# A change to a kernel

A Trainium2 kernel in raw Bass. Each change is traced through the code before it is run; then its result is given, and at the end why.

## The inputs

From the reference program:

~~~python
D_MODEL = 1024
BATCH = 1
SEQ = 512
DEPTH = 1
D_MIX = D_MODEL
D_HG = D_MIX // 2
HG_HEAD_DIM = 128
HG_HEADS = D_HG // HG_HEAD_DIM
D_RG = D_MIX - D_HG
RG_BLOCKS = 8
RG_BLOCK_DIM = D_RG // RG_BLOCKS
RG_CONV_W = 4
RG_CONV_LEFT = RG_CONV_W // 2
RG_C = 8.0
D_FF = 2816
CHUNK = 64
EPS = 1e-6
N_MOD = 9
IN_COLS = 5 * D_HG + 2 * D_RG
kernel_name = "hymba_hgrn2_rglru_macaron_adaln"
~~~

The reference program's inputs, by name, type and shape:

~~~text
x: float32 [1, 512, 1024]
c: float32 [1, 1024]
w_ada: float32 [1, 1024, 9216]
b_ada: float32 [1, 9216]
ffn1_norm: float32 [1, 1024]
ffn1_w1: float32 [1, 1024, 2816]
ffn1_w3: float32 [1, 1024, 2816]
ffn1_w2: float32 [1, 2816, 1024]
mix_norm: float32 [1, 1024]
w_in: float32 [1, 1024, 3584]
hg_lb_fwd: float32 [2, 512]
hg_lb_bwd: float32 [2, 512]
hg_out_norm: float32 [1, 128]
rg_conv_w: float32 [1, 4, 512]
rg_conv_b: float32 [1, 512]
rg_wa_fwd: float32 [1, 8, 64, 64]
rg_ba_fwd: float32 [1, 512]
rg_wx_fwd: float32 [1, 8, 64, 64]
rg_bx_fwd: float32 [1, 512]
rg_lam_fwd: float32 [1, 512]
rg_wa_bwd: float32 [1, 8, 64, 64]
rg_ba_bwd: float32 [1, 512]
rg_wx_bwd: float32 [1, 8, 64, 64]
rg_bx_bwd: float32 [1, 512]
rg_lam_bwd: float32 [1, 512]
w_out: float32 [1, 1024, 1024]
ffn2_norm: float32 [1, 1024]
ffn2_w1: float32 [1, 1024, 2816]
ffn2_w3: float32 [1, 1024, 2816]
ffn2_w2: float32 [1, 2816, 1024]
final_norm: float32 [1024]
~~~

## The kernel

This version passes the check below. Parts that the changes do not touch are left out, as marked.

~~~python
from contextlib import ExitStack
from itertools import islice
import numpy as np
import concourse.bass as bass
from concourse import mybir
F32 = mybir.dt.float32
F32R = mybir.dt.float32r
U8 = mybir.dt.uint8
ALU = mybir.AluOpType
ACT = mybir.ActivationFunctionType
P = 128
HALF = P // 2
T = 512
HT = T // 2
D = 1024
FF = 2816
KD = D // P
KF = FF // P
TC = T // P
HEADS = 4
RT = 4
N_MOD = 9
EPS = 1e-6
UNIT = KD * P
# ... lines 25 to 30 left out
PLAIN = 4
U_FFN1 = 0
U_DOWN1 = U_FFN1 + 2 * PLAIN
U_MIX = U_DOWN1 + KF
N_Z = 28
U_OUT = U_MIX + N_Z
# ... lines 37 to 40 left out
PAIRS = (KF - PLAIN) // 2
# ... lines 42 to 57 left out
DOWN_ROWS, MIX_ROWS = 40, 8
# ... lines 59 to 67 left out
def build(nc, xt, wu, ws, wada, c_rows, vecs_in, bd_in, consts_in, out):
    with ExitStack() as ctx:
        place = [nc.sbuf_base + (-nc.sbuf_base) % 64]
        def at(name, shape, dt, offset):
            n = int(np.prod(shape[1:])) * (1 if dt == U8 else 4)
            return nc.alloc_sbuf_tensor_at(name, shape, dt, offset=offset), offset + (n + 63) // 64 * 64
        def sb(name, shape, dt=F32):
            t, place[0] = at(name, shape, dt, place[0])
            return t
        def on_line(offset, phase):
            return offset + (phase - offset) % LINES
        def sem(name):
            return ctx.enter_context(nc.semaphore(name))
        x = sb("x", [P, KD, T])
        h_at = place[0]
        hhi = sb("hhi", [P, KD, T], F32R)
        hlo = sb("hlo", [P, KD, T], F32R)
# ... lines 85 to 92 left out
        whi, wlo = whiw[0][:, :, 0:UNIT], wlow[0][:, :, 0:UNIT]
        hi4, lo4 = (w[0][:, :, 0:UNIT].rearrange("p u (q n) -> p u q n", q=2) for w in (hi4w, lo4w))
        vecs = sb("vecs", [P, N_VEC])
        ident = sb("ident", [P, P])
        ones = sb("ones", [P, P])
        epst = sb("epst", [P, 1])
        cs32 = sb("cs32", [P, KD, COLUMNS])
        mods = sb("mods", [P, N_MOD * KD])
        scale = sb("scale", [P, 3 * KD])
        gates = sb("gates", [P, 3 * KD])
        rms = sb("rms", [P, TC])
        rinv = sb("rinv", [P, TC])
        tmp = sb("tmp", [P, 2, T])
        small = sb("small", [P, 136])
        sp4, nsp4 = small[:, 0:8], small[:, 8:16]
        lbm, omh = small[:, 16:24], small[:, 24:32]
# ... lines 109 to 114 stand in the diff
        raw2, off = at("raw2", [P, 2, UNIT], F32, off)
        rows, _ = at("rows", [P, 2, T], F32, off)
        sq, _ = at("sq", [P, 4, T], F32, arena + 2 * KF * T * 4)
        outt, _ = at("outt", [P, KD, T], F32, h_at)
        off = arena
        ghi2, _ = at("ghi2", [P, KF, T], F32R, off)
        forms, off = at("forms", [P, 4, 2, KD // 2 * HT], F32R, off + PLAIN * T * 4)
        xs, off = at("xs", [P, 2, T], F32, off)
        sraw_a0, off = at("sraw_a0", [P, 4, T], F32, off)
# ... lines 124 to 129 stand in the diff
        lox, off = at("lox", [P, 3, T], F32R, on_line(off, PHASE + 192))
        sraw_a = (sraw_a0, raw[:].rearrange("p u (q n) -> p (u q) n", q=2))
        sraw_b = (sraw_b0, sraw_b1)
        g2_at = on_line(off, PHASE)
        g2, off = at("g2", [P, KF, T], F32, g2_at)
        glo2, _ = at("glo2", [P, KF, T], F32R, g2_at)
        h32, t_at = at("h32", [P, KD, T], F32, g2_at + PLAIN * T * 4)
# ... lines 137 to 143 left out
        p1c, off = at("p1c", [P, 2, HT], F32, c_at)
        u2, off = at("u2", [P, HT], F32, off)
        u34, off = at("u34", [P, 2, HT], F32, off)
# ... lines 147 to 152 stand in the diff
        vn, off = at("vn", [P, TC, T], F32, off)
        pt, off = at("pt", [P, TC * TC, P], F32, off)
        w3, off = at("w3", [P, 2, 3, T], F32, off)
# ... lines 156 to 161 left out
        tot, off = at("tot", [P, 2, TC], F32, off)
        etot, off = at("etot", [P, 2, 2, TC], F32, off)
        lgend, off = at("lgend", [P, TC], F32, off)
        masks, _ = at("masks", [P, 5, 32], U8, off)
        fine, _ = at("fine", [P, TC, 32], F32, off + 192)
# ... lines 167 to 182 left out
        psum = ctx.enter_context(nc.psum_tensor("psum", [P, 8, T], F32))
        bank = [psum[:, b, :] for b in range(8)]
        def modq(q):
            return bank[6][:, 4 + 4 * q:8 + 4 * q]
# ... lines 187 to 195 stand in the diff
            return sq if n == 2 else sq2
        def half_sums(n, hf):
            return bank[6 + hf][:, 0:2]
        def half_rb(n, hf):
            return bank[6 + hf][:, 0:HT]
        def half_out(n, d, hf):
# ... lines 202 to 209 stand in the diff
            return X_AT[n] + d + 1 + 2 * hf
        def scaled(n, d):
            if n == 2 and d % 3 == 2:
                return csum[:, 0:T]
# ... lines 214 to 227 left out
        hi_done, lo_done, unit_used = sem("hi_done"), sem("lo_done"), sem("unit_used")
        ones_set, cs_done, small_done = sem("ones_set"), sem("cs_done"), sem("small_done")
        ada_added, mod_ready = sem("ada_added"), sem("mod_ready")
        cols_ready = sem("cols_ready")
        c_loaded, csr_loaded, csr_done = sem("c_loaded"), sem("csr_loaded"), sem("csr_done")
        sq_done, sq_added, sq_used = sem("sq_done"), sem("sq_added"), sem("sq_used")
        rms_done, rinv_done = sem("rms_done"), sem("rinv_done")
        rb_done, htmp_done = sem("rb_done"), sem("htmp_done")
        hhi_done, hlo_done = sem("hhi_done"), sem("hlo_done")
        zq_done, gelu_done = sem("zq_done"), sem("gelu_done")
        silu_done, gate_prod, ghi_done, glo_done = sem("silu_done"), sem("gate_prod"), sem("ghi_done"), sem("glo_done")
        half_done, x_part = sem("half_done"), sem("x_part")
# ... lines 240 to 244 left out
        g2hi_done, g2lo_done = sem("g2hi_done"), sem("g2lo_done")
        h32_done, t32_done, fhi_done, flo_done = sem("h32_done"), sem("t32_done"), sem("fhi_done"), sem("flo_done")
        x_ready, out_ready, stored = sem("x_ready"), sem("out_ready"), sem("stored")
# ... lines 248 to 253 stand in the diff
        rg_step, rg_scanned = sem("rg_step"), sem("rg_scanned")
        clamped, k_done, ln_done = sem("clamped"), sem("k_done"), sem("ln_done")
        cum_step, cum_ready, tot_ready, etot_done = sem("cum_step"), sem("cum_ready"), sem("tot_ready"), sem("etot_done")
# ... lines 257 to 265 left out
        def mod(name, i=0, n=1):
            m = MODS.index(name) * KD + i
            return mods[:, m:m + n]
        SHIFT = ("sh1", "sh2", "sh3")
        STEPS = 4 + len(LEVELS)
        COARSE = (3, 4)
        W = 32
# ... lines 273 to 321 left out
        def _(sp_):
# ... lines 323 to 339 left out
            def unit_pair(j):
                for s in range(2):
                    sp_.wait_ge(lo_done, 2 * j + (s - 1))
# ... lines 343 to 352 left out
            for n in range(2):
# ... lines 354 to 356 left out
                if n == 0:
                    sp_.wait_ge(lo_done, 5)
# ... lines 359 to 361 left out
                sp_.wait_ge(lo_done, u_down)
# ... lines 363 to 372 left out
                for d in range(KD):
                    sp_.wait_ge(out_ready, KD * hf + d + 1)
                    sp_.dma_start(out[d * P:(d + 1) * P, cols(hf)], outt[:, d, cols(hf)]).then_inc(stored, 16)
# ... lines 376 to 381 stand in the diff
                    pool.wait_ge(sq_done, SQUARES_AT[n] + 4)
                    nc.gpsimd.tensor_tensor(sq[:, 0:2, :], sq[:, 0:2, :], sq[:, 2:4, :], ALU.add).then_inc(sq_added, 1)
                    pool.wait_ge(sq_added, ADDED_AT[n] + 1)
                    nc.gpsimd.tensor_tensor(sq[:, 0, :], sq[:, 0, :], sq[:, 1, :], ALU.add).then_inc(sq_added, 1)
# ... lines 386 to 395 stand in the diff
                               ).then_inc(sum_loaded[s], 16)
            def long_sums(j, s):
                if not (opens(j) and s == 0):
                    pool.wait_ge(slo_done, 8 * j + (4 * s - 1))
                pool.wait_ge(sum_loaded[s], 16 * j + 16)
                nc.gpsimd.tensor_tensor(xs[:, 0, :], sraw_a[s][:, 2, :], sraw_a[s][:, 0, :], ALU.add).then_inc(xs_done, 1)
                pool.wait_ge(third_loaded[s], 16 * j + 16)
                pool.wait_ge(xs_done, 4 * j + (2 * s + 1))
                nc.gpsimd.tensor_tensor(xs[:, 1, :], xs[:, 0, :], sraw_b[s][:], ALU.add).then_inc(xs_done, 1)
# ... lines 405 to 417 stand in the diff
                    pool.wait_ge(ada_added, r - 3)
                pool.dma_start(ada[r % 4][:], wada[16 + r]).then_inc(ada_loaded[r % 4], 16)
            def down_rows(n):
                pool.wait_ge(slo_done, 4 * GROUPS * (n + 1))
                pool.dma_start(csr[:], c_rows).then_inc(csr_loaded, 16)
                first, behind = (0, DOWN_ROWS) if n == 0 else (DOWN_ROWS + MIX_ROWS, 8 * (N_MOD - 2))
                for r in range(first, behind):
# ... lines 425 to 427 left out
                    if r == 28:
                        add_squares(1, 0)
# ... lines 430 to 432 left out
            pool.wait_ge(unit_used, U_MIX)
            pool.wait_ge(sq_used, USED_AT[2])
# ... lines 435 to 443 left out
            for r in range(DOWN_ROWS, DOWN_ROWS + MIX_ROWS):
                load_row(r)
            for ct in range(RT):
# ... lines 447 to 454 stand in the diff
            add_squares(3, 1)
        @block.scalar
        def _(act):
            def hi(j, slot):
                act.wait_ge(raw_loaded[slot], 16 if isinstance(j, int) and j == 0 else 16 * j)
                if not (isinstance(j, int) and j == 0):
                    act.wait_ge(unit_used, 2 * j + (slot - 1))
                nc.scalar.activation(whi[:, slot, :], raw[:, slot, :], ACT.Copy).then_inc(hi_done, 1)
            def hi_u(u):
                if u < N_UNITS:
# ... lines 465 to 472 stand in the diff
            def root_half(n, hf):
                act.wait_ge(sq_used, USED_AT[n] + 3 + hf)
# ... lines 475 to 481 stand in the diff
                nc.scalar.activation(sq0[:, d, :], x[:, d, :], ACT.Square).then_inc(sq_done, 1)
            def hi_extra(slot):
                act.wait_ge(extra_loaded[slot], 16)
                nc.scalar.activation(whi2[:, slot, :], raw2[:, slot, :], ACT.Copy).then_inc(hi_done, 1)
            def h_copy(n, d):
                nc.scalar.activation(h32[:, d, :], scaled(n, d), ACT.Identity, bias=mod(SHIFT[n], d)).then_inc(h32_done, 1)
            def first_h(d):
                act.wait_ge(block_ready, 2 * (d // 2) + 1)
                act.wait_ge(htmp_done, d + 1)
                nc.scalar.activation(hhi[:, d, :], tmp[:, d % 2, :], ACT.Identity, bias=mod("sh1", d)).then_inc(hhi_done, 1)
            def rows_copy(q):
# ... lines 493 to 495 left out
                nc.scalar.activation(rows[:, q % 2, :], bank[4], ACT.Copy).then_inc(rows_copied, 1)
            def h_upper(n, d, hf=0):
                act.wait_ge(htmp_done, tile_at(n, d, hf))
                at_ = cols(hf) if n == 1 and d < 4 else slice(0, T)
                nc.scalar.activation(hhi[:, d, at_], scaled(n, d)[:, at_], ACT.Identity,
                                     bias=mod(SHIFT[n], d)).then_inc(hhi_done, 1)
            def turn(n, u):
# ... lines 503 to 512 left out
                if n == 1:
                    h_upper(n, 3, 0)
                    hi_u(u + 1)
                root_half(n, 1)
                if n == 1:
                    for d in range(KD):
                        h_upper(n, d, 1)
                        if d == 4:
                            hi_u(u + 2)
            def hi_second(slot):
                act.wait_ge(raw_loaded[slot], 32)
                act.wait_ge(unit_used, slot + 1)
                nc.scalar.activation(whi[:, slot, :], raw[:, slot, :], ACT.Copy).then_inc(hi_done, 1)
            def up_step(n, f, fp, i):
# ... lines 527 to 533 stand in the diff
                elif f:
                    hi_second(0)
                act.wait_ge(unit_used, 2 * j + 1)
                if n or f:
                    act.wait_ge(gate_prod, f + PLAIN * n)
                nc.scalar.activation(silu_of, bank[fp], ACT.Silu).then_inc(silu_done, 1)
                if is_last:
                    group_upper(PAIRS * n, 0, 0)
                    group_upper(PAIRS * n, 0, 1)
                elif not is_early:
                    hi(j + 1, 1)
                elif f:
                    hi_second(1)
                act.wait_ge(gate_prod, f + (PLAIN * n + 1))
                nc.scalar.activation(ghi2[:, f, :], g32_of, ACT.Copy).then_inc(ghi_done, 1)
            def group_upper(j, s, part):
                if opens(j) and s == 0:
                    if part < 2:
                        act.wait_ge(unit_used, DOWN_AT[j // PAIRS] - 1 + part)
                else:
                    act.wait_ge(prod_done, 14 * j + (7 * s - (5, 3, 1, 0)[part]))
                if part == 3:
                    act.wait_ge(third_loaded[s], 16 * j + 16)
                if part < 2:
                    act.wait_ge(sum_loaded[s], 16 * j + 16)
                    src, dst = sraw_a[s][:, 2 * part:2 * part + 2, :], hi4[:, part]
                elif part == 2:
                    act.wait_ge(xs_done, 4 * j + (2 * s + 2))
                    src, dst = xs[:], hix[:, 0:2, :]
                else:
                    src, dst = sraw_b[s][:], hix[:, 2, :]
                nc.scalar.activation(dst, src, ACT.Copy).then_inc(shi_done, 1)
            def first_copy(j, s):
# ... lines 567 to 569 left out
                nc.scalar.activation(p1c[:, s, :], sum_bank(0, s), ACT.Copy).then_inc(p1_copied, 1)
            def group_silu(j):
                act.wait_ge(prod_done, 14 * j + 7)
                if opens(j):
                    act.wait_ge(gate_prod, PLAIN * (j // PAIRS + 1))
                else:
                    act.wait_ge(g2_done, 2 * j)
                nc.scalar.activation(silu2[:, 0:HT], sum_bank(6, 0), ACT.Silu).then_inc(silu2_done, 1)
# ... lines 578 to 603 left out
            def ffn_up(n):
                j0 = PAIRS * n
# ... lines 606 to 683 left out
            def z_post(m):
# ... lines 685 to 692 left out
                src = z_bank(m)
# ... lines 694 to 700 left out
                else:
# ... lines 702 to 704 left out
                    slot = {"f": 0, "q": 1, "b": 2}[what]
                    nc.scalar.activation(w3[:, i % 2, slot, :], src, ACT.Tanh, scale=0.5).then_inc(z_evac, 1)
            def logs(h):
                if h:
                    act.wait_ge(cum_ready, 2 * h)
                for lane in range(2):
                    c = 4 * lane + h
                    act.wait_ge(clamped, 2 * h + lane + 1)
                    nc.scalar.activation(lg[:, 517 * lane:517 * lane + T], w3[:, h % 2, 2 * lane, :], ACT.Ln,
                                         bias=lbm[:, c:c + 1], scale=omh[:, c:c + 1]).then_inc(ln_done, 1)
                for lane in range(2):
# ... lines 716 to 718 left out
                    nc.scalar.activation(k, k, ACT.Identity, bias=omk[:, c:c + 1],
                                         scale=nomh[:, c:c + 1]).then_inc(k_done, 1)
            def gate_post(dr, ct):
# ... lines 722 to 725 left out
                nc.scalar.activation(ra[:, ct, :], bank[gate_bank(dr, ct)], ACT.Tanh, bias=half_b[:, gi:gi + 1],
                                     scale=0.5).then_inc(gate_evac, 1)
                nc.scalar.activation(ri[:, ct, :], bank[gate_bank(dr, ct) + 1], ACT.Tanh, bias=half_b[:, 8 + gi:9 + gi],
                                     scale=0.5).then_inc(gate_evac, 1)
                act.wait_ge(gate_evac, 2 * gi + 1)
                nc.scalar.activation(rt[:, ct, :], ra[:, ct, :], ACT.Tanh, bias=sp4[:, gi:gi + 1],
                                     scale=sp4[:, gi:gi + 1]).then_inc(tanh_done, 1)
# ... lines 733 to 739 left out
            def rg_exp(dr, ct):
                gi = RT * dr + ct
                act.wait_ge(tanh_done, gi + 1)
                nc.scalar.activation(ra[:, ct, :], ra[:, ct, :], ACT.Exp, bias=nsp4[:, gi:gi + 1],
                                     scale=nsp4[:, gi:gi + 1]).then_inc(a_done, 1)
# ... lines 745 to 771 left out
            def decay_far(h):
                act.wait_ge(qk_done, 10 * h + 2)
                act.wait_ge(etot_done, h + 1)
                for i, (e, lane, c, by) in enumerate(((0, 0, 3, 2), (1, 0, 0, 1), (1, 1, 0, 1), (0, 1, 3, 2))):
                    ins = nc.scalar.activation(far[:, i, :], qk[:, e, lane, c * P:(c + 1) * P], ACT.Copy,
                                               scale=etot[:, h % 2, lane, by:by + 1])
                ins.then_inc(far_done, 1)
            def block_copy(h, s):
# ... lines 780 to 782 left out
                src = score_bank(h, s)
# ... lines 784 to 787 left out
                else:
                    p4 = pt[:].rearrange("p (a b) t -> p a b t", a=TC)
                    dst = {1: p4[:, 0:2, 2:4, :], 2: p4[:, 2:4, 0:2, :], 3: pt[:, 0:16:5, :]}[s]
                    src = (src.rearrange("p (b t) -> p b t", b=4) if s == 3
# ... lines 792 to 802 left out
            def o_root(h):
                act.wait_ge(osum_done, h + 1)
                nc.scalar.activation(rms[:], sums(4), ACT.Sqrt, bias=epst[:],
                                     scale=1.0 / P).then_inc(orms_done, 1)
# ... lines 807 to 809 left out
            def y_upper(k):
# ... lines 811 to 815 left out
                src = hr[:, k, :] if k < RT else on[:, k - RT, :]
# ... lines 817 to 839 left out
            for r in range(HEADS):
# ... lines 841 to 849 left out
                for g, steps in enumerate(STEPS_AT[r == 3]):
# ... lines 851 to 891 left out
                    if r == 3:
                        if g and g % 2 == 0:
                            hi_u(U_OUT + g // 2 + 1)
                        if g == 1:
                            y_upper(2)
                            y_upper(3)
                        if g == 2:
                            y_upper(4)
# ... lines 900 to 918 stand in the diff
        def _(dve):
            def lo(j, slot):
                dve.wait_ge(hi_done, 2 * j + (slot + 1))
                nc.vector.tensor_tensor(wlo[:, slot, :], raw[:, slot, :], whi[:, slot, :],
                                        ALU.subtract).then_inc(lo_done, 1)
            def lo_u(u):
                if u < N_UNITS:
                    lo(u // 2, u % 2)
            def ada_row(r):
# ... lines 928 to 930 left out
                if k == 0 and r:
                    dve.wait_ge(mod_ready, r // 8)
                nc.vector.tensor_tensor_reduce(ada[r % 4][:], ada[r % 4][:], csr[:], 1.0, 0.0, ALU.mult, ALU.add,
                                               modt[:, k:k + 1]).then_inc(ada_added, 1)
                if k == 7:
                    j = r // 8 + 2
                    dve.wait_ge(ada_added, r + 1)
                    nc.vector.tensor_tensor(mods[:, 8 * j:8 * j + 8], modt[:],
                                            vecs[:, 8 * j + VEC["b_ada"]:8 * j + VEC["b_ada"] + 8], ALU.add).then_inc(mod_ready, 1)
            def add_first_squares(i):
                dve.wait_ge(sq_done, 4 * i + 4)
                a = 4 * i
                nc.vector.tensor_tensor(sq0[:, a:a + 2, :], sq0[:, a:a + 2, :], sq0[:, a + 2:a + 4, :], ALU.add
                                        ).then_inc(sq_added, 1)
                dve.wait_ge(sq_added, 2 * i + 1)
                nc.vector.tensor_tensor(sq0[:, a, :], sq0[:, a, :], sq0[:, a + 1, :], ALU.add).then_inc(sq_added, 1)
            def rows_add(q):
                dve.wait_ge(rows_done, 2 * q + 2)
                dve.wait_ge(rows_copied, q + 1)
                nc.vector.tensor_tensor(rows[:, q % 2, :], rows[:, q % 2, :], bank[5], ALU.add).then_inc(rows_added, 1)
# ... lines 951 to 957 left out
            def block_columns(q):
                if q == LAST:
                    dve.wait_ge(late_added, 4)
                    src = modt[:, 0:4]
                else:
                    dve.wait_ge(block_summed, q + 1)
                    src = modq(q)
# ... lines 965 to 979 left out
            def first_lower(d):
                dve.wait_ge(hhi_done, d + 1)
                nc.vector.scalar_tensor_tensor(hlo[:, d, :], tmp[:, d % 2, :], mod("sh1", d), hhi[:, d, :], ALU.add,
                                               ALU.subtract).then_inc(hlo_done, 1)
            def lower_extra(slot):
                dve.wait_ge(hi_done, 3 + slot)
                nc.vector.tensor_tensor(wlo2[:, slot, :], raw2[:, slot, :], whi2[:, slot, :], ALU.subtract
                                        ).then_inc(lo_done, 1)
# ... lines 988 to 993 left out
            def h_scaled(n, d, hf=0):
# ... lines 995 to 1000 left out
                elif n != 2 and d >= 2:
                    dve.wait_ge(hlo_done, tile_at(n, d - 2, 1 if d >= 4 else hf))
                by = scale[:, KD * n + d:KD * n + d + 1]
                if n == 2:
                    nc.vector.scalar_tensor_tensor(scaled(n, d), x[:, d, :], by, rb(n), ALU.mult, ALU.mult
                                                   ).then_inc(htmp_done, 1)
                elif d >= 4:
                    two = [t.rearrange("p (h t) -> p h t", h=2) for t in (tmp[:, d % 2, :], x[:, d, :])]
                    nc.vector.scalar_tensor_tensor(two[0], two[1], by, psum[:, 6:8, 0:HT], ALU.mult, ALU.mult
                                                   ).then_inc(htmp_done, 1)
# ... lines 1011 to 1016 stand in the diff
                nc.vector.scalar_tensor_tensor(hlo[:, d, at_], scaled(n, d)[:, at_], mod(SHIFT[n], d), hhi[:, d, at_], ALU.add,
                                               ALU.subtract).then_inc(hlo_done, 1)
            def first_turn(u):
# ... lines 1020 to 1025 left out
                lo_u(u)
# ... lines 1027 to 1034 left out
                lo_u(u + 1)
                for d in range(KD + 1):
                    if d == 6:
                        lo_u(u + 2)
                    if d < KD:
                        h_scaled(1, d, 1)
                    if d:
                        h_lower(1, d - 1, 1)
            def up_step(n, f, fp, i):
# ... lines 1044 to 1051 stand in the diff
                dve.wait_ge(silu_done, f + (PLAIN * n + 1))
                if after_first:
                    dve.wait_ge(glo_done, f + PLAIN * n)
                nc.vector.tensor_tensor(g32_of, silu_of, bank[2 + fp], ALU.mult).then_inc(gate_prod, 1)
                if is_last:
                    group_lower(PAIRS * n, 0, 1)
                elif after_first:
                    lo(j + 1, 1)
                dve.wait_ge(ghi_done, f + (PLAIN * n + 1))
                nc.vector.tensor_tensor(glo2[:, f, :], g32_of, ghi2[:, f, :], ALU.subtract).then_inc(glo_done, 1)
            def update(n, d, src):
                if n == 1:
                    dve.wait_ge(unit_used, U_OUT + max(OUT_BLOCKS.index((KD - 1, d)) // 8 + 1, 5 + (d > 1)))
                else:
                    dve.wait_ge(unit_used, DOWN_AT[n // 2] + HALF_UNITS
                                + (0 if d < 4 else PAIR_UNITS + d - 3))
                nc.vector.scalar_tensor_tensor(x[:, d, :], src, gates[:, KD * n + d:KD * n + d + 1], x[:, d, :],
                                               ALU.mult, ALU.add).then_inc(x_ready, 1)
            def update_part(n, d):
                dve.wait_ge(unit_used, DOWN_AT[n // 2] + HALF_UNITS + PAIR_UNITS)
                nc.vector.scalar_tensor_tensor(x[:, d, :], bank[d - 4], gates[:, KD * n + d:KD * n + d + 1], x[:, d, :],
                                               ALU.mult, ALU.add).then_inc(x_part, 1)
            def update_half(n, d, hf):
                if hf == 0:
                    dve.wait_ge(half_done, n + d - 5)
                else:
                    dve.wait_ge(unit_used, DOWN_AT[n // 2] + HALF_UNITS + PAIR_UNITS + d - 3)
                dve.wait_ge(x_part, n + d - 5)
                nc.vector.scalar_tensor_tensor(x[:, d, cols(hf)], half_out(n + 1, d, hf), gates[:, KD * n + d:KD * n + d + 1],
                                               x[:, d, cols(hf)], ALU.mult, ALU.add).then_inc(x_ready, 1)
            def gate_columns(n):
                dve.wait_ge(mod_ready, (1, 4, 7)[n])
                nc.vector.tensor_scalar(gates[:, KD * n:KD * n + KD], mod(("g1", "g2", "g3")[n], 0, KD), (0.5, 1.0, 0.5)[n], None,
                                        ALU.mult).then_inc(cols_ready, 1)
            def scale_columns(n):
                dve.wait_ge(mod_ready, (3, 6)[n - 1])
# ... lines 1088 to 1120 left out
            def group_lower(j, s, part):
# ... lines 1122 to 1124 left out
                if part < 2:
                    src, up, dst = sraw_a[s][:, 2 * part:2 * part + 2, :], hi4[:, part], lo4[:, part]
                elif part == 2:
                    src, up, dst = xs[:], hix[:, 0:2, :], lox[:, 0:2, :]
                else:
                    src, up, dst = sraw_b[s][:], hix[:, 2, :], lox[:, 2, :]
# ... lines 1131 to 1165 left out
            def token_sum(i, a, b):
                f, t = FORM_ORDER[i]
                dst = t32[:, t, :].rearrange("p (k t) -> p k t", t=HT)
# ... lines 1169 to 1203 left out
            def ffn_up(n):
                j0 = PAIRS * n
# ... lines 1206 to 1297 left out
            def convolve(ct):
                dve.wait_ge(z_evac, ct + 1)
                dve.wait_ge(rxp_zero, 2)
                for j in range(4):
                    tap = vec("conv_w", 4 * j + ct)
                    src = rxp[:, ct, j:j + T]
# ... lines 1304 to 1333 left out
            def z_post(m):
                what, i = Z_UNITS[m]
                lo_u(U_MIX + m + 2)
                if what in "qg":
                    dst = w3[:, i % 2, 1, :] if what == "q" else sg[:, i, :]
# ... lines 1339 to 1407 left out
            def mask_in_block(h, s):
# ... lines 1409 to 1411 left out
                src = score_bank(h, s)[:, 0:TC * W].rearrange("p (b t) -> p b t", b=TC)
# ... lines 1413 to 1435 left out
            def y_lower(k):
                dve.wait_ge(yhi_done, k + 1)
                src = hr[:, k, :] if k < RT else on[:, k - RT, :]
# ... lines 1439 to 1467 left out
            for r in range(HEADS):
# ... lines 1469 to 1543 left out
                else:
                    o_norm(2)
                    lo_u(U_OUT + 4)
            y_lower(6)
            rms_inverse(3, orms_done, orinv_done)
# ... lines 1549 to 1561 stand in the diff
                if d < KD:
# ... lines 1563 to 1568 stand in the diff
                if d == 0:
                    dve.wait_ge(rb_done, ROOTS_AT[3] + hf + 1)
                nc.vector.scalar_tensor_tensor(outt[:, d, cols(hf)], x[:, d, cols(hf)], vec("norm3", d), half_rb(3, hf),
# ... lines 1572 to 1585 left out
        def _(pe):
            def three(dst, slot, col, rhi, rlo, start, stop, up=whi, low=wlo):
                a, b = up[:, slot, col:col + P], low[:, slot, col:col + P]
                nc.tensor.matmul(dst, a, rhi, start=start, stop=False)
                nc.tensor.matmul(dst, a, rlo, start=False, stop=False)
# ... lines 1591 to 1606 stand in the diff
                for s in range(2):
                    pe.wait_ge(lo_done, 2 * j + (s + 1))
                    if not (isinstance(f, int) and f < 2) or n:
                        pe.wait_ge((silu_done, gate_prod)[s], f + (PLAIN * n - 1))
                    for k in range(KD):
                        ins = three(bank[2 * s + fp], s, k * P, hhi[:, k, :], hlo[:, k, :], k == 0, k == KD - 1)
                    ins.then_inc(unit_used, 1)
            def down_unit(n, half, slot, rhs, first, last, wait_for):
                wait_for()
                for t in range(2):
                    rhi, rlo = rhs(t)
                    for d in range(4):
                        ins = three(bank[(4, 0)[half] + d], slot, (4 * t + d) * P, rhi, rlo, first and t == 0,
                                    last and t == 1 and (half == 0 or d >= 2))
                ins.then_inc(unit_used, 1)
            def rhs_of(n, k):
                return lambda t: tuple(g[:, bass.ds(k + t, 1), :].rearrange("p a t -> p (a t)") for g in (ghi2, glo2))
            def product(j, s, i):
                first = opens(j)
                if i == 0:
                    if not first:
                        pe.wait_ge((silu2_done, g2_done)[s], 2 * j - 1)
                    elif s:
                        pe.wait_ge(gate_prod, PLAIN * (j // PAIRS + 1))
# ... lines 1631 to 1638 left out
                if i == 4 and first and s == 0:
                    pe.wait_ge(gate_prod, PLAIN * (j // PAIRS + 1))
# ... lines 1641 to 1644 left out
                dst = sum_bank(i, s)
# ... lines 1646 to 1663 left out
            def ffn_down(n):
                u0 = DOWN_AT[n]
                behind = PAIRS * (n + 1)
# ... lines 1667 to 1677 left out
                def wait_second():
                    pe.wait_ge(lo_done, u + 1)
                    pe.wait_ge(g2_done, 2 * behind)
                down_unit(n, 1, u % 2, rhs_of(n, 0), True, False, wait_second)
                with pe.Fori(0, (PAIR_UNITS - 3) // 2) as i:
                    for s in range(2):
                        v = u + 1 + s
                        def wait_in(v=v):
                            pe.wait_ge(lo_done, 2 * i + (v + 1))
                        down_unit(n, 1, v % 2, rhs_of(n, 4 * i + (2 + 2 * s)), False, False, wait_in)
                for s in range(2):
                    v = u0 + HALF_UNITS + PAIR_UNITS - 2 + s
                    def wait_pair(v=v):
                        pe.wait_ge(lo_done, v + 1)
# ... lines 1692 to 1695 left out
                def last_blocks(d, hf, ks):
                    v = unit_of(d)
                    if (d, hf) == (7, 1):
                        pe.wait_ge(x_ready, x_at(norm, 6))
# ... lines 1700 to 1703 left out
                for d in (4, 5):
                    pe.wait_ge(lo_done, unit_of(d) + 1)
                    for k in range(8):
                        rhi, rlo = rhs_of(n, KF - 8 + k)(0)
                        ins = three(bank[d - 4], unit_of(d) % 2, k * P, rhi, rlo, False, k == 7)
                    ins.then_inc(unit_used, 1)
                    if d == 4:
                        norm_sums(norm, 0)
                for d in (6, 7):
                    pe.wait_ge(lo_done, unit_of(d) + 1)
                    last_blocks(d, 0, range(8)).then_inc(half_done, 1)
                    if d == 7:
                        norm_sums(norm, 1)
                last_blocks(6, 1, range(4))
                half_sums_of(norm, 0)
                last_blocks(6, 1, range(4, 8)).then_inc(unit_used, 1)
# ... lines 1720 to 1739 stand in the diff
                for slot in (2, 3):
                    for c in (2 * hf, 2 * hf + 1):
                        ins = nc.tensor.matmul(half_sums(n, hf)[:, c % 2:c % 2 + 1], squares(n)[:, slot, c * P:(c + 1) * P], ones[:, 0:1],
                                               start=False, stop=(slot == 3), skip_group_check=True)
                ins.then_inc(sq_used, 1)
# ... lines 1745 to 1751 left out
            def keep_busy(b, n):
                for _ in range(n):
                    nc.tensor.matmul(bank[b][:, 0:P], ident[:], ones[:], start=True, stop=True)
# ... lines 1755 to 1759 left out
            def norm_rb(n):
                pe.wait_ge(rinv_done, ROOTS_AT[n] + 1)
                spread_roots(rb(n)).then_inc(rb_done, 1)
# ... lines 1763 to 1832 left out
            def z_half(m, part, hf=0):
# ... lines 1834 to 1837 left out
                if what == "v":
# ... lines 1839 to 1841 left out
                    for c in range(TC) if i >= 2 else (2 * hf, 2 * hf + 1):
                        dst, cc = bank[V_BANK[c]], slice(c * P, (c + 1) * P)
# ... lines 1844 to 1860 left out
            def gate_sums(dr, ct):
# ... lines 1862 to 1869 left out
                for w in range(2):
                    for a in (0, HALF):
                        b = a if w == 0 else HALF - a
                        src = (xc[:, ct, :], xsw[:, gi % 2, :])[w]
# ... lines 1874 to 1876 left out
            def scores(h, s):
# ... lines 1878 to 1884 left out
                dst = score_bank(h, s)
# ... lines 1886 to 1939 left out
            def out_blocks(first, behind):
                for n in range(first, behind):
                    k, o = OUT_BLOCKS[n]
                    u = U_OUT + n // 8
                    if n % 8 == 0:
                        pe.wait_ge(lo_done, u + 1)
                    if n == OUT_BLOCKS.index((0, 6)):
                        pe.wait_ge(on_done, HEADS)
                    if n == 0:
                        pe.wait_ge(z_evac, EVACS[-1])
                        pe.wait_ge(gate_evac, 16)
                    if n == OUT_BLOCKS.index((0, 4)):
                        evac_wait(pe, 3, STEPS - 1)
                    if o == 0:
                        pe.wait_ge(y_ready, k + 1)
                    ins = three(bank[o], u % 2, n % 8 * P, yhi[:, k, :], ylo[:, k, :], k == 0, k == KD - 1)
                    if n % 8 == 7:
                        ins.then_inc(unit_used, 1)
# ... lines 1958 to 1991 left out
            o_rb(2)
            pv(3)
            out_blocks(24, 26)
# ... lines 1995 to 2009 stand in the diff
            half_sums_of(3, 1)
            keep_busy(2, 4)
            half_rb_of(3, 1)
# ... lines 2013 to 2019 left out
def _quarters(w):
    b = w[:, PLAIN * P:].reshape(2, KD // 2, P, PAIRS, 2, P).transpose(3, 4, 0, 2, 1, 5).reshape(PAIRS, 2, 2, P, T)
# ... lines 2022 to 2081 left out
~~~

## The check

Each version is built for the chip and then run in the instruction-level simulator with its race detector on. The run must end, and the outputs must be finite and agree with the reference within bounds. A version can fail by a data race, a semaphore race, a deadlock, NaN or inf, wrong values, a read of memory that it has not written, or a refusal by the build. The simulator fills memory that was never written with NaN and refuses most reads of bytes that still belong to an earlier tile.

## Change 1, to the kernel above

~~~diff
--- before.py
+++ after.py
@@ -109,6 +109,9 @@
         nomh, omk = small[:, 120:128], small[:, 128:136]
         half_b, half_gain = small[:, 56:72], small[:, 72:73]
         modt = sb("modt", [P, KD])
+        sh_parts = sb("sh_parts", [P, KD, 2], F32R)
+        sh_pair = sb("sh_pair", [P, 2, 2])
+        sh_sum = sb("sh_sum", [P, 2])
         arena = on_line(place[0], PHASE)
         off = arena
         early, off = at("early", [P, BLOCKS, KD, T], F32, off)
@@ -124,6 +127,7 @@
         sraw_b0, off = at("sraw_b0", [P, T], F32, off)
         sraw_b1, off = at("sraw_b1", [P, T], F32, off)
         csr, _ = at("csr", [P, D], F32, off - 4 * D)
+        uhi, ulo = (at(f"u{part}", [P, KD, T], F32R, arena + (PLAIN + KD * p) * T * 4)[0] for p, part in enumerate(("hi", "lo")))
         ada = tuple(at(f"ada{i}", [P, D], F32, a)[0] for i, a in
                     enumerate((off - 12 * D, off - 8 * D, off, off + 4 * D)))
         hix, off = at("hix", [P, 3, T], F32R, on_line(off, PHASE + 64))
@@ -147,6 +151,8 @@
         csum, off = at("csum", [P, 2 * T], F32, off)
         silu2, off = at("silu2", [P, 2 * T], F32, off)
         silu_of, g32_of = silu2[:, 0:T], csum[:, 0:T]
+        third_of = p1c[:].rearrange("p u t -> p (u t)")
+        rb_sb = csum[:, T:2 * T]
         yhi, _ = at("yhi", [P, KD, T], F32R, h_at)
         ylo, _ = at("ylo", [P, KD, T], F32R, h_at + KD * T * 4)
         off = arena
@@ -187,9 +193,9 @@
         def of_block(t, q):
             return t[:, 0:2 * KD].rearrange("p (m d) -> p m d", m=2)[:, :, 2 * q:2 * q + 2]
         def sums(n):
-            return bank[(6, 7, 0, 7, 7)[n]][:, 0:TC]
+            return bank[(6, 7, 4, 7, 7)[n]][:, 0:TC]
         def rb(n):
-            return bank[(7, 7, 1, 7, 7)[n]]
+            return bank[(7, 7, 5, 7, 7)[n]]
         def cols(hf):
             return slice(hf * HT, hf * HT + HT)
         def squares(n):
@@ -202,8 +208,10 @@
             return bank[(4, 5, 3, 4)[2 * hf + d - 6]][:, 0:HT]
         V_BANK = (2, 5, 3, 4)
         SQUARES_AT = (0, 8, 18, 26)
-        ADDED_AT = (0, 4, 7, 11)
-        USED_AT = (0, 3, 7, 10)
+        ADDED_AT = (0, 4, 7, 13)
+        USED_AT = (0, 3, 7, 8)
+        SLOT2 = (0, 1, 2, 3, 2, 3, 1, 3)
+        FREED2 = (0, 0, 0, 0, 1, 1, 2, 3)
         ROOTS_AT = (0, 1, 3, 4)
         X_AT = (0, 0, 10, 18)
         def x_at(n, d, hf=0):
@@ -248,6 +256,10 @@
         masks_set = sem("masks_set")
         v_copied, z_evac, rxp_zero = sem("v_copied"), sem("z_evac"), sem("rxp_zero")
         conv_step, xc_ready = sem("conv_step"), sem("xc_ready")
+        uhi_done, ulo_done = sem("uhi_done"), sem("ulo_done")
+        sh_hi_done, sh_lo_done = sem("sh_hi_done"), sem("sh_lo_done")
+        sh_copied, sh_added, first_scaled = sem("sh_copied"), sem("sh_added"), sem("first_scaled")
+        rb_copied = sem("rb_copied")
         xsw_loaded = [sem(f"xsw_loaded{i}") for i in range(2)]
         gates_summed, gate_evac, tanh_done, a_done = sem("gates_summed"), sem("gate_evac"), sem("tanh_done"), sem("a_done")
         a2_done, one_a2, root_done = sem("a2_done"), sem("one_a2"), sem("root_done")
@@ -376,6 +388,13 @@
             sp_.wait_ge(stored, 16 * 2 * KD)
         @block.gpsimd
         def _(pool):
+            def add_third_squares():
+                for i, (dst, src, behind) in enumerate(((slice(0, 2), slice(2, 4), 4), (0, 1, 4), (2, 3, 6), (0, 2, 6),
+                                                        (0, 1, 7), (0, 3, 8))):
+                    pool.wait_ge(sq_done, SQUARES_AT[2] + behind)
+                    if i:
+                        pool.wait_ge(sq_added, ADDED_AT[2] + i)
+                    nc.gpsimd.tensor_tensor(sq[:, dst, :], sq[:, dst, :], sq[:, src, :], ALU.add).then_inc(sq_added, 1)
             def add_squares(n, part):
                 sq = squares(n)
                 if part == 0:
@@ -386,10 +405,6 @@
                 else:
                     pool.wait_ge(sq_done, SQUARES_AT[n] + 6)
                     nc.gpsimd.tensor_tensor(sq[:, 0, :], sq[:, 0, :], sq[:, 1, :], ALU.add).then_inc(sq_added, 1)
-                    if n == 2:
-                        pool.wait_ge(sq_done, SQUARES_AT[n] + 7)
-                        pool.wait_ge(sq_added, ADDED_AT[n] + 3)
-                        nc.gpsimd.tensor_tensor(sq[:, 0, :], sq[:, 0, :], sq[:, 2, :], ALU.add).then_inc(sq_added, 1)
             def add_fourth(j, s):
                 pool.wait_ge(base_loaded[s], 32 * j + 32)
                 pool.dma_start(sraw_a[s][:, 1:3, :], twice(quarter(j, s, 3)), accum_op=ALU.add
@@ -405,13 +420,13 @@
             def up_sums(n):
                 j0 = PAIRS * n
                 add_fourth(j0, 0)
+                long_sums(j0, 0)
                 add_fourth(j0, 1)
-                long_sums(j0, 0)
                 with pool.Fori(j0, j0 + PAIRS - 1) as j:
+                    long_sums(j, 1)
                     add_fourth(j + 1, 0)
-                    long_sums(j, 1)
+                    long_sums(j + 1, 0)
                     add_fourth(j + 1, 1)
-                    long_sums(j + 1, 0)
                 long_sums(j0 + PAIRS - 1, 1)
             def load_row(r):
                 if r % (DOWN_ROWS + MIX_ROWS) >= 4:
@@ -447,8 +462,7 @@
                 square_a(0, ct)
             for ct in range(RT):
                 square_a(1, ct)
-            add_squares(2, 0)
-            add_squares(2, 1)
+            add_third_squares()
             up_sums(1)
             down_rows(1)
             add_squares(3, 0)
@@ -465,8 +479,19 @@
                     hi(u // 2, u % 2)
             def square(n, d):
                 act.wait_ge(x_ready, x_at(n, d))
-                act.wait_ge(sq_used, USED_AT[n] + (d >= 4))
-                nc.scalar.activation(squares(n)[:, d % 4, :], x[:, d, :], ACT.Square).then_inc(sq_done, 1)
+                if n == 2 and d >= 4:
+                    act.wait_ge(sq_added, ADDED_AT[n] + FREED2[d])
+                else:
+                    act.wait_ge(sq_used, USED_AT[n] + (d >= 4))
+                slot = SLOT2[d] if n == 2 else d % 4
+                nc.scalar.activation(squares(n)[:, slot, :], x[:, d, :], ACT.Square).then_inc(sq_done, 1)
+            def u_upper(d):
+                act.wait_ge(x_ready, x_at(2, d))
+                nc.scalar.activation(uhi[:, d, :], x[:, d, :], ACT.Copy, scale=scale[:, 2 * KD + d:2 * KD + d + 1]
+                                     ).then_inc(uhi_done, 1)
+            def shift_upper():
+                act.wait_ge(mod_ready, 5)
+                nc.scalar.activation(sh_parts[:, :, 0], mod("sh3", 0, KD), ACT.Copy).then_inc(sh_hi_done, 1)
             def square_half(n, d, hf):
                 act.wait_ge(x_ready, x_at(n, d, hf))
                 nc.scalar.activation(squares(n)[:, d % 4, cols(hf)], x[:, d, cols(hf)], ACT.Square).then_inc(sq_done, 1)
@@ -475,7 +500,7 @@
                 nc.scalar.activation(rms[:, 2 * hf:2 * hf + 2], half_sums(n, hf), ACT.Sqrt, bias=epst[:],
                                      scale=1.0 / D).then_inc(rms_done, 1)
             def root(n):
-                act.wait_ge(sq_used, USED_AT[n] + 3)
+                act.wait_ge(sq_used, USED_AT[n] + (1 if n == 2 else 3))
                 nc.scalar.activation(rms[:], sums(n), ACT.Sqrt, bias=epst[:], scale=1.0 / D).then_inc(rms_done, 1)
             def first_square(d):
                 act.wait_ge(x_loaded[d // 2], 16)
@@ -527,7 +552,15 @@
                 j = (U_FFN1, U_FFN2)[n] // 2 + 2 * i + fp
                 is_early = n == 0 and f < 2
                 is_last = f == PLAIN - 1
-                if is_last:
+                if n and f == 0:
+                    act.wait_ge(first_scaled, 1)
+                    act.wait_ge(sh_added, 1)
+                    nc.scalar.activation(silu_of, silu_of, ACT.Silu, bias=sh_sum[:, 0:1]).then_inc(silu_done, 1)
+                    hi(j + 2, 0)
+                    act.wait_ge(gate_prod, PLAIN + 1)
+                    nc.scalar.activation(ghi2[:, f, :], g32_of, ACT.Copy).then_inc(ghi_done, 1)
+                    return
+                if is_last or n and f == 1:
                     pass
                 elif not is_early:
                     hi(j + 1, 0)
@@ -900,19 +933,24 @@
                             y_upper(5)
             o_copy(3)
             y_upper(6)
+            shift_upper()
             o_root(3)
             hi_u(U_OUT + 5)
             y_upper(7)
             for d in range(KD):
                 if d in (0, 2, 4):
                     hi_u(U_OUT + 6 + d // 2)
-                if d == KD - 1:
-                    hi_u(U_OUT + 9)
+                u_upper(d)
                 square(2, d)
+            hi_u(U_OUT + 9)
             root(2)
+            hi_u(U_OUT + 10)
             for d in range(KD):
                 h_upper(2, d)
                 h_copy(2, d)
+                if d == 4:
+                    hi_u(U_OUT + 11)
+            nc.scalar.activation(rb_sb, rb(2), ACT.Copy).then_inc(rb_copied, 1)
             ffn_up(1)
             ffn_down(1)
         @block.vector
@@ -1011,6 +1049,14 @@
                 else:
                     nc.vector.scalar_tensor_tensor(tmp[:, d % 2, cols(hf)], x[:, d, cols(hf)], by, half_rb(n, hf), ALU.mult,
                                                    ALU.mult).then_inc(htmp_done, 1)
+            def u_lower(d):
+                dve.wait_ge(uhi_done, d + 1)
+                nc.vector.scalar_tensor_tensor(ulo[:, d, :], x[:, d, :], scale[:, 2 * KD + d:2 * KD + d + 1], uhi[:, d, :], ALU.mult,
+                                               ALU.subtract).then_inc(ulo_done, 1)
+            def shift_lower():
+                dve.wait_ge(sh_hi_done, 1)
+                nc.vector.tensor_tensor(sh_parts[:, :, 1], mod("sh3", 0, KD), sh_parts[:, :, 0], ALU.subtract
+                                        ).then_inc(sh_lo_done, 1)
             def h_lower(n, d, hf=0):
                 dve.wait_ge(hhi_done, tile_at(n, d, hf))
                 at_ = cols(hf) if n == 1 and d < 4 else slice(0, T)
@@ -1044,8 +1090,27 @@
                 j = (U_FFN1, U_FFN2)[n] // 2 + 2 * i + fp
                 after_first = n or f
                 is_last = f == PLAIN - 1
+                if n and f == 0:
+                    dve.wait_ge(unit_used, 2 * j + 2)
+                    nc.vector.tensor_copy(sh_pair[:], psum[:, 6:8, 0:2]).then_inc(sh_copied, 1)
+                    dve.wait_ge(rb_copied, 1)
+                    nc.vector.tensor_tensor(silu_of, rb_sb, bank[0], ALU.mult).then_inc(first_scaled, 1)
+                    dve.wait_ge(sh_copied, 1)
+                    nc.vector.tensor_tensor(sh_sum[:], sh_pair[:, :, 0], sh_pair[:, :, 1], ALU.add).then_inc(sh_added, 1)
+                    nc.vector.tensor_tensor(third_of, rb_sb, bank[2], ALU.mult).then_inc(first_scaled, 1)
+                    dve.wait_ge(first_scaled, 2)
+                    dve.wait_ge(sh_added, 1)
+                    dve.wait_ge(silu_done, PLAIN + 1)
+                    nc.vector.scalar_tensor_tensor(g32_of, third_of, sh_sum[:, 1:2], silu_of, ALU.add, ALU.mult
+                                                   ).then_inc(gate_prod, 1)
+                    lo(j + 2, 0)
+                    dve.wait_ge(ghi_done, PLAIN + 1)
+                    nc.vector.tensor_tensor(glo2[:, f, :], g32_of, ghi2[:, f, :], ALU.subtract).then_inc(glo_done, 1)
+                    return
                 if is_last:
                     group_lower(PAIRS * n, 0, 0)
+                elif n and f == 1:
+                    pass
                 elif after_first:
                     lo(j + 1, 0)
                 dve.wait_ge(unit_used, 2 * j + 2)
@@ -1549,13 +1614,19 @@
             o_norm(3)
             lo_u(U_OUT + 5)
             y_lower(7)
+            shift_lower()
             gate_columns(1)
             scale_columns(2)
             dve.wait_ge(cols_ready, 4)
             for d in range(KD):
                 if d in (0, 4, 7):
                     lo_u(U_OUT + (6 if d == 0 else 7 if d == 4 else 8))
+                if d == KD - 1:
+                    u_lower(d - 1)
                 update(1, d, bank[d])
+                if 0 < d < KD - 1:
+                    u_lower(d - 1)
+            u_lower(KD - 1)
             lo_u(U_OUT + 9)
             rms_inverse(2, rms_done, rinv_done, ROOTS_AT[2])
             for d in range(KD + 1):
@@ -1563,6 +1634,8 @@
                     h_scaled(2, d)
                 if d:
                     h_lower(2, d - 1)
+                if d in (2, 6):
+                    lo_u(U_OUT + 10 + d // 4)
             ffn_up(1)
             ffn_down(1)
             def final(d, hf):
@@ -1591,16 +1664,35 @@
                 return nc.tensor.matmul(dst, b, rhi, start=False, stop=stop)
             def up_step(n, f, fp, i):
                 j = (U_FFN1, U_FFN2)[n] // 2 + 2 * i + fp
-                if isinstance(f, int) and f == 0:
-                    for t in range(KD + 2):
-                        for s, k in ((0, t), (1, t - 2)):
+                if n and f == 0:
+                    for s in range(2):
+                        pe.wait_ge(lo_done, 2 * j + 1 + s)
+                        for k in range(KD):
+                            if s == 0:
+                                if k == KD - 1:
+                                    third_norm_sums()
+                                pe.wait_ge(ulo_done, k + 1)
+                            three(bank[2 * s], s, k * P, uhi[:, k, :], ulo[:, k, :], k == 0, k == KD - 1)
+                        pe.wait_ge(sh_lo_done, 1)
+                        for k in range(KD):
+                            nc.tensor.matmul(bank[6 + s][:, 0:2], whi[:, s, k * P:k * P + P], sh_parts[:, k, :], start=k == 0,
+                                             stop=False)
+                            ins = nc.tensor.matmul(bank[6 + s][:, 0:2], wlo[:, s, k * P:k * P + P], sh_parts[:, k, :], start=False,
+                                                   stop=k == KD - 1)
+                        ins.then_inc(unit_used, 1)
+                        if s == 0:
+                            norm_rb(2)
+                    return
+                if n and f == 1:
+                    for t in range(KD + 4):
+                        for s, k in ((0, t), (1, t - 4)):
                             if not 0 <= k < KD:
                                 continue
                             if k == 0:
                                 pe.wait_ge(lo_done, 2 * j + 1 + s)
                             if s == 0:
                                 pe.wait_ge(hlo_done, tile_at(2, k, 0))
-                            ins = three(bank[2 * s], s, k * P, hhi[:, k, :], hlo[:, k, :], k == 0, k == KD - 1)
+                            ins = three(bank[2 * s + 1], s, k * P, hhi[:, k, :], hlo[:, k, :], k == 0, k == KD - 1)
                             if k == KD - 1:
                                 ins.then_inc(unit_used, 1)
                     return
@@ -1720,20 +1812,21 @@
                 last_blocks(7, 1, range(2))
                 half_rb_of(norm, 0)
                 last_blocks(7, 1, range(2, 8)).then_inc(unit_used, 1)
+            def third_norm_sums():
+                pe.wait_ge(sq_added, ADDED_AT[2] + 6)
+                for c in range(TC):
+                    ins = nc.tensor.matmul(sums(2)[:, c:c + 1], sq[:, 0, c * P:(c + 1) * P], ones[:, 0:1], start=(c == 0),
+                                           stop=True, skip_group_check=True)
+                ins.then_inc(sq_used, 1)
             def norm_sums(n, part):
                 if part == 0:
                     pe.wait_ge(x_ready, x_at(n, 3))
-                    if n != 2:
-                        pe.wait_ge(x_part, n + 1)
-                if part < 2:
-                    pe.wait_ge(sq_added, ADDED_AT[n] + 2 + (2 if n == 2 else 1) * part)
-                else:
-                    pe.wait_ge(sq_done, SQUARES_AT[n] + 8)
+                    pe.wait_ge(x_part, n + 1)
+                pe.wait_ge(sq_added, ADDED_AT[n] + 2 + part)
                 for c in range(TC):
-                    dst = sums(2)[:, c:c + 1] if n == 2 else half_sums(n, c // 2)[:, c % 2:c % 2 + 1]
-                    ins = nc.tensor.matmul(dst, squares(n)[:, (0, 0, 3)[part], c * P:(c + 1) * P], ones[:, 0:1],
-                                           start=(part == 0 and c % (4 if n == 2 else 2) == 0), stop=(part == 2),
-                                           skip_group_check=True)
+                    dst = half_sums(n, c // 2)[:, c % 2:c % 2 + 1]
+                    ins = nc.tensor.matmul(dst, squares(n)[:, 0, c * P:(c + 1) * P], ones[:, 0:1],
+                                           start=(part == 0 and c % 2 == 0), stop=False, skip_group_check=True)
                 ins.then_inc(sq_used, 1)
             def half_sums_of(n, hf):
                 pe.wait_ge(sq_done, SQUARES_AT[n] + 8 + 2 * hf)
@@ -1995,15 +2088,7 @@
             o_sums(3)
             out_blocks(26, 28)
             o_rb(3)
-            out_blocks(28, 58)
-            norm_sums(2, 0)
-            out_blocks(58, 64)
-            norm_sums(2, 1)
-            keep_busy(2, 3)
-            norm_sums(2, 2)
-            keep_busy(2, 3)
-            norm_rb(2)
-            keep_busy(2, 11)
+            out_blocks(28, 64)
             ffn_up(1)
             ffn_down(1)
             keep_busy(2, 4)
~~~

### Trace

1. The hunks, in order.
 - New SBUF: `sh_parts`, `sh_pair`, `sh_sum`. `uhi`/`ulo` are laid over the arena; `third_of` is on `p1c`, `rb_sb` on the second half of `csum`.
 - `sums(2)`/`rb(2)` move from banks 0/1 to 4/5. `ADDED_AT[3]` becomes 13 and `USED_AT[3]` 8; `SLOT2`/`FREED2` are added.
 - Eight semaphores are added.
 - Pool: `add_third_squares` replaces `add_squares(2, …)`; `up_sums` is reordered.
 - ACT: `square`, `u_upper`, `shift_upper`, `root`, the f=0 and f=1 branches, moved `hi_u` calls, the copy to `rb_sb`.
 - DVE: `u_lower`, `shift_lower`, the f=0 and f=1 branches, moved `lo_u` calls.
 - PE: f=0 on u before the norm, f=1 staggered, `third_norm_sums`; `norm_sums` loses its n==2 arms; the tail loses `norm_sums(2, …)`, `norm_rb(2)` and `keep_busy`.

2. Square slots. Pool's first add folds slots 2,3 into 0,1 (sq_added 8). d=4 and d=5 go to slots 2 and 3 after `ADDED_AT[n] + 1` = 8. The second add folds slot 1 into 0 (9); d=6 takes slot 1 after 9. The third folds 3 into 2 after sq_done 24 (10); d=7 takes slot 3 after 10. The rest need 24, 25, 26 squares and end at 13. Every Pool add after the first waits for the previous one. All eight squares enter once.

3. Are the shifted constants right? Six adds: 7+6 = 13 = `ADDED_AT[3]`. One increment from `third_norm_sums`: 7+1 = 8 = `USED_AT[3]`, and `root(2)` waits for 8. For n=3, two `norm_sums` and one `half_sums_of` give 11 = `USED_AT[3] + 3`, which `root_half` expects at hf=0. `norm_sums` keeps +2 and +3 for n=1 and 3. Counts agree.

4. Does uhi land on live mixing data? Offsets are arena+8192 to 24576 for uhi and to 40960 for ulo. `vn` ends at 8192, `pt` at 16384, `w3` at 28672; left-out tensors follow. `u_upper(0)` waits x_ready from `update(1, 0)`, which waits unit_used at least U_OUT+5. That is behind `pv(3)` in the PE stream, where matmuls complete in order, and behind the y chain. The last pt read is therefore finished. The exact left-out tensors cannot be checked, but the same chain covers what feeds y.

5. Do forms overwrite u while PE reads it? `forms` is 4·2·1024·4 = 32768 bytes from arena+8192: exactly uhi plus ulo. U_MIX=30, U_OUT=58, so the FFN2 units begin at 66. ACT's `hi_u(U_OUT + 11)` is unit 69 and waits unit_used 68, meaning both f=0 units are done. It stands at d==4, before `h_copy(2, 5)` and `ffn_up(1)`. DVE's `lo_u` of unit 69 at d==6 follows that hi. Both possible writers are behind PE's reads.

6. Out loop order. `u_lower(d-1)` needs `u_upper(d-1)`, which needs `update(1, d-1)`: already issued by DVE. ACT at d=2 runs hi of unit 65 (unit_used 64) and at d=4 hi of unit 66 (unit_used 65). Unit 64 needs lo 64, done by DVE at d=0. At d=7 DVE lowers unit 66, then u_lower(6), update 7, u_lower(7), then unit 67, whose hi waits 66, all out blocks. ACT's square(2,4) waits for x_ready of update(1, 4) and for Pool's adds of earlier squares. No cycle is seen here.

7. Scale and shift sources. `scale` for n=2 is behind `dve.wait_ge(cols_ready, 4)`, and x_ready carries it to ACT. sh3 is modulation 6; row blocks start at j=2, so j=6 raises mod_ready to 5, what `shift_upper` waits for; the third scale uses 6 and the third gate 7, consistent. The forty rows before the mix supply it. DVE waits sh_hi_done, PE sh_lo_done.

8. PE f=0. j=33. s=0 waits lo_done 67 (unit 66) and ulo_done k+1. Is bank 0 free? ulo_done 1 implies x_ready of update 0, which read it; by k=7 all updates are over, so banks 2, 4, 6, 7 are free. `third_norm_sums` waits sq_added 13, whose squares also follow all updates. Shift sums start once per bank with k==0. unit_used becomes 67; then `norm_rb(2)` writes bank 5; s=1 gives 68.
   Cycle check: root needs only sq_used 8; `rms_inverse` sits after lo of unit 67 (hi needs 66). ACT then converts unit 68 at unit_used 67, before any h tile. Unit 69 needs 68, reached by PE after `norm_rb`, not needing h. DVE lowers 68 at d=2 and 69 at d=6. PE f=1 waits lo_done 69 and 70. Each earlier wait can be met.

9. f=0 evacuation. DVE waits unit_used 68 before reading banks 6,7,0,2. ACT's `rb_sb` copy reads bank 5 after `h_copy(2, 7)`, which is behind the last h_scaled, so the two engines do not read bank 5 together; afterwards DVE waits rb_copied and reads SBUF. `sh_copied`, `first_scaled` 2 and `sh_added` 1 are all waited before their DVE readers, which matters since the Trainium skill says DRAIN does not order a same-engine read-after-write. ACT's Silu waits first_scaled 1 and sh_added 1. `g32_of` follows rb_copied, so the csum tile of d=5 is no longer read by ACT.

10. f=1 and on. f=0 now issues `hi(j + 2, 0)`, unit 70, at unit_used 69; f=1 skips its own slot-0 call and issues unit 71. DVE does the same with lo. The order 70, 71, 72, 73 is kept. PE f=2 waits silu_done 5 for bank 0 and gate_prod 5 for bank 2; both come after the DVE reads. f=1 uses banks 1,3, whose updates are done. silu_done, gate_prod, ghi_done and glo_done each advance once for f=0.

11. Arithmetic: W(x·scale·r + shift) = r·W(x·scale) + W·shift. The two columns carry the upper and lower shift, with whi and wlo both applied, and are added in sh_sum. Column 0 biases the gate, column 1 the product. ACT Copy with a pointer scale already occurs in `decay_far`; the F32R operands are written as F32R. No value is missing.

12. Pool's up_sums. New order: fourth(j0,0), long(j0,0), fourth(j0,1), then long(j,1), fourth(j+1,0), long(j+1,0), fourth(j+1,1). Each long follows its own fourth. long(j+1,0) waits slo_done 8j+7, which needs long(j,1), already issued; long(j,1) waits 8j+3, which needs long(j,0). The SP loads are partly left out, so their waits remain unseen; nothing printed depends on the moved fourth sooner.

13. Space: about 192 bytes are added before the arena, then rounding by `on_line`; the total cannot be formed. Eight semaphores raise no printed limit.

14. Weighing: no fault follows from the printed lines. The riskiest new access is uhi/ulo over forms and old mixing storage; the `unit_used` wait inside the hi of unit 69 closes the later side, the x_ready wait in `u_upper` the earlier. The version is expected to pass, with left-out ffn_up lines and overlays as the remaining risk.

Verdict before the run: it passes the check (chance of passing: 78 in 100).

### Result

The version passed the check.

## Why change 1 passed

A near version failed with a data race:

~~~text
PsumBankConflict: PSUM bank conflict (core 0): Activation READ(psum) and the earlier DVE READ(psum) both use PSUM bank 5, partitions 0-31, and nothing orders them: the earlier instruction is DVE instruction #771 and engine Activation is only synchronized with DVE instructions through #770.
[cut]
~~~

From that version to this one:

~~~diff
--- before.py
+++ after.py
@@ -258,5 +258,5 @@
         conv_step, xc_ready = sem("conv_step"), sem("xc_ready")
         uhi_done, ulo_done = sem("uhi_done"), sem("ulo_done")
-        sh_hi_done, sh_lo_done, sh_multiplied = sem("sh_hi_done"), sem("sh_lo_done"), sem("sh_multiplied")
+        sh_hi_done, sh_lo_done = sem("sh_hi_done"), sem("sh_lo_done")
         sh_copied, sh_added, first_scaled = sem("sh_copied"), sem("sh_added"), sem("first_scaled")
         rb_copied = sem("rb_copied")
@@ -949,8 +949,7 @@
                 h_upper(2, d)
                 h_copy(2, d)
-                if d == 0:
-                    nc.scalar.activation(rb_sb, rb(2), ACT.Copy).then_inc(rb_copied, 1)
                 if d == 4:
                     hi_u(U_OUT + 11)
+            nc.scalar.activation(rb_sb, rb(2), ACT.Copy).then_inc(rb_copied, 1)
             ffn_up(1)
             ffn_down(1)
@@ -1093,5 +1092,5 @@
                 is_last = f == PLAIN - 1
                 if n and f == 0:
-                    dve.wait_ge(sh_multiplied, 2)
+                    dve.wait_ge(unit_used, 2 * j + 2)
                     nc.vector.tensor_copy(sh_pair[:], psum[:, 6:8, 0:2]).then_inc(sh_copied, 1)
                     dve.wait_ge(rb_copied, 1)
~~~

The easiest place to break is bank 5, which now holds `rb(2)`. DVE reads it in all eight `h_scaled(2, d)` calls, and ACT must also read it once for `rb_sb`.

This version keeps the ACT read last: `nc.scalar.activation(rb_sb, rb(2), ACT.Copy).then_inc(rb_copied, 1)` stands after the loop. By then ACT has passed the wait on `htmp_done` in `h_upper(2, 7)`, so every DVE read of bank 5 is complete. Afterwards DVE waits `rb_copied` and takes the factor from `rb_sb`, in SBUF, not from bank 5.

The near version made the copy under `if d == 0:`, when ACT had waited for the first tile only. The message says ACT "is only synchronized with DVE instructions through #770", while #771 reads bank 5. The ACT read is this copy, the only ACT instruction that differs between the two versions. Likely #770 is `h_scaled(2, 0)` and #771 is `h_scaled(2, 1)`; the message does not name them.

The deciding rule is in the message and in the Trainium skill's PSUM page: two engines may not access one bank and quadrant unordered, reads against reads included. That page measured ScalarE-read with VectorE-read colliding on trn2.

The two versions also differ in `sh_multiplied` against `unit_used`; that wait does not order the bank 5 reads in the message.

The trace in hindsight. The forecast was right. Step 9 decided it: it set ACT's `rb_sb` copy after `h_copy(2, 7)`, behind the last `h_scaled`, so "the two engines do not read bank 5 together". That is exactly the pair the near version left open. Step 14 ranked uhi/ulo over `forms` as riskier.

The recounts hold: sq_added 13, sq_used 8 and 11, unit_used 67 and 68, the 32768 bytes of `forms`.

Steps resting on left-out lines include 4 (mixing tensors behind `w3`), 5 (the writers of `forms`), 7 (the order of `MODS`), 12 (SP loads, `slo_done`) and 13 (the space total). The pass settles these for the simulator under this check; a chip was not run.

To carry over. When a change adds a second engine's read of a PSUM bank that another engine reads repeatedly in a loop, check that the new read is ordered against every one of those reads, since unordered read against read on one bank and quadrant also collides.
